# A change to a kernel

A Trainium2 kernel in raw Bass. Each change is traced through the code before it is run; then its result is given, and at the end why.

## The inputs

From the reference program:

~~~python
D_MODEL = 1024
BATCH = 1
SEQ = 512
DEPTH = 2
N_A_LAYERS = DEPTH // 2
N_B_LAYERS = DEPTH - N_A_LAYERS
CHUNK = 128
GMLP_WIDTH = 2 * D_MODEL
GMLP_GROUPS = 16
GMLP_GROUP_DIM = GMLP_WIDTH // GMLP_GROUPS
N_HEADS = 16
HEAD_DIM = D_MODEL // N_HEADS
Q_BLOCK = 128
FFN_HIDDEN = -(-8 * D_MODEL // (3 * 256)) * 256
EPS = 1e-6
DEPTH_2 = 1
D_PLE = 256
M_HEADS = 4
M_QK = 128
M_V = 256
M_WIDTH = M_HEADS * M_V
M_CHUNK = 64
CONV_W = 4
A_HEADS = 8
A_DH = 64
A_WIDTH = A_HEADS * A_DH
IDX_HEADS = 8
IDX_DH = 64
TOPK_MAX = 256
REL_BUCKETS = 32
REL_MAX_DIST = 128
D_MIX = M_WIDTH + A_WIDTH
PROJ_SIZES = [
    M_HEADS * M_QK,
    M_HEADS * M_QK,
    M_WIDTH,
    M_WIDTH,
    M_WIDTH,
    2 * M_HEADS,
    A_WIDTH,
    A_WIDTH,
    A_WIDTH,
    A_WIDTH,
    IDX_HEADS * IDX_DH,
    IDX_DH,
    IDX_HEADS,
]
PROJ_TOTAL = int(sum(PROJ_SIZES))
SPLIT_POINTS = [int(v) for v in np.cumsum(PROJ_SIZES)[:-1]]
_drawn_inputs = setup_inputs
def setup_inputs(seed=0):
    out = dict(first_inputs(seed))
    for name, value in second_inputs(seed + 1).items():
        if name != "x":
            out[name + "_2"] = value
    return out
def setup_inputs(seed=0):
    import zlib
    import numpy as np
    out = dict(_drawn_inputs(seed))
    spreads = {}
    factors = {'pre_mix_g': 2.991,
     'post_ffn_g': 2.735,
     'a_b_in': 8.0,
     'a_ln_g': 8.0,
     'a_ln_b': 48.082,
     'kv_ada_b': 7.92,
     'kv_norm_g': 3.852,
     'k_norm_g': 8.0,
     'b_q_norm_g': 6.575,
     'rel_bias_2': 3.218,
     'm_norm_2': 3.551}
    for name, (base, spread) in spreads.items():
        noise = np.random.default_rng([zlib.crc32(name.encode()), seed]).standard_normal(out[name].shape)
        drawn = base * np.exp(spread * noise) if base else spread * noise
        out[name] = __import__('jax').numpy.asarray(drawn.astype(out[name].dtype))
    for name, factor in factors.items():
        out[name] = (out[name] * factor).astype(out[name].dtype)
    return out
~~~

## The kernel

This version passes the check below. Parts that the changes do not touch are left out, as marked.

~~~python
from contextlib import ExitStack
import numpy as np
import concourse.bass as bass
from concourse import mybir
from concourse.alu_op_type import AluOpType as ALU
F32 = mybir.dt.float32
F32R = mybir.dt.float32r
ACT = mybir.ActivationFunctionType
ds = bass.ds
P = 128
T = 512
NB = T // P
D = 1024
DC = D // P
# ... lines 15 to 18 left out
NH, DH = 16, 64
MH, MQK, MV = 4, 128, 256
AH = 8
IH = 8
# ... lines 23 to 27 left out
COLS = 256
KU = 4
RING = 4
REL_BUCKETS, REL_MAX_DIST = 32, 128
ADA_PE = 2
ADA_SETUP = 8
ADA_PAIRS = ADA_SETUP - 2
ADA_WIDE = 1024
# ... lines 36 to 41 stand in the diff
REL_COPIES = 32
O_MQ, O_MV, O_MO, O_MZ = 0, 1024, 2048, 3072
O_IF, O_AQ, O_AV, O_AZ, O_IXQ, O_IXK, O_IXW = 4096, 4104, 5128, 5640, 6152, 6664, 6728
def distance_buckets():
# ... lines 46 to 83 left out
def build_program(nc, io):
    S = number_stages()
    ctx = ExitStack()
    with ctx:
        def sem(name):
            return ctx.enter_context(nc.semaphore(name))
# ... lines 90 to 97 left out
        K = 1024
# ... lines 99 to 133 left out
        inv_diag = place("inv_diag", [P, NB, P])
        gate_row = place("gate_row", [P, T])
        tmp = place("tmp", [P, 4, T])
        ada_acc = place("ada_acc", [P, 2, COLS])
        iw = place("iw", [P, NB, IH])
# ... lines 139 to 173 left out
        gate = place("gate", [P, DC, T], at=ph + 48 * K)
        fx = {
# ... lines 176 to 192 left out
        ixq = place("ixq", [P, 4, T], at=ph + 34 * K)
        ixk = place("ixk", [P, T], at=ph + 42 * K)
# ... lines 195 to 209 left out
        dx = {
# ... lines 211 to 221 left out
        ms = ctx.enter_context(nc.psum_tensor("ms", [P, T], F32))
        ada_ps = ctx.enter_context(nc.psum_tensor("ada_ps", [P, T], F32))
        aux = ctx.enter_context(nc.psum_tensor("aux", [P, 2, T], F32))
# ... lines 225 to 254 left out
        xw_ps, xw_read, iw_ps, ix_ps, ix_relu, ix_added = (sem(n) for n in (
# ... lines 256 to 271 left out
        fx.update(q=q_fox, k=k_fox, v=v_fox, pairs=NH // 2, toeplitz=False, rb_dmas=1, mb_free=None,
                  banks_free=((acc_read["act"], 2 + S["gate"].read0 + S["gate"].groups),))
        dx.update(q=aq, k=ak, v=av, pairs=AH // 2, toeplitz=True, rb_dmas=P // REL_COPIES, banks_free=(), mb_free=(m_s_ready, MH + 1))
        block = ctx.enter_context(nc.Block())
        def times(eng, n, body, unroll=False, first=0):
            if n - first <= 1 or unroll:
                for i in range(first, n):
                    body(i)
            else:
                with eng.Fori(first, n) as i:
                    body(i)
# ... lines 283 to 328 left out
        for st in STAGES:
            st.dmas = 2 if st.name.startswith("gu") else 1
        total = [0] * RING
        for st in STAGES:
# ... lines 333 to 351 left out
        def load_group(sp, name, i, j):
            st = S[name]
            for x in range(len(st.units[j])):
                load_unit(sp, st, src_of[name], i, j, x)
        def load_stage(sp, name, ada=None, unroll=False, skip=0):
            st = S[name]
            def group(i, j):
                load_group(sp, name, i, j)
                if ada:
                    ada(i, j)
            def body(i):
                group(i, 0)
                group(i, 1)
            if skip % 2:
                group(skip // 2, 1)
            first = (skip + 1) // 2
            if unroll or st.iters - first <= 1 or st.per_body % RING:
                for i in range(first, st.iters):
                    body(i)
            else:
                with sp.Fori(first, st.iters) as i:
                    body(i)
# ... lines 374 to 377 left out
        def bank(b):
            return acc[:, b // 2, b % 2, :]
        OUT_BANKS = [[bank(0), bank(1), bank(2), bank(3)], [aux[:, 0, :], aux[:, 1, :], ms[:], ada_ps[:]]]
# ... lines 381 to 388 stand in the diff
            return bank(at)[:, T - width:T] if s == NB - 1 else bank(at)[:, 0:width]
        XG_BANKS = [ms[:], ada_ps[:]]
        WIDTH = [P * (b + 1) for b in range(NB)]
        OFF = [sum(WIDTH[:b]) for b in range(NB)]
        TW = [P * (NB - s) for s in range(NB)]
        TOFF = [sum(TW[:s]) for s in range(NB)]
        T_BANKS = [(aux[:, 0, :], (0,)), (aux[:, 1, :], (1, 3)), (ms[:, T // 2:T], (2,))]
        S_BANKS = [[bank(0)[:, 0:P], bank(2)[:, 0:T // 2], bank(0)[:, P:T], bank(1)],
                   [bank(3)[:, 0:P], bank(2)[:, T // 2:T], bank(3)[:, P:T], ada_ps[:]]]
        S_PARTS = [[(0, 0), (0, 1), (1, 0), (2, 1)], [(2, 0), (1, 1), (3, 0), (3, 1)]]
        L_PARTS = [[(0, 0), (1, 0)], [(2, 0), (3, 0)], [(0, 1), (2, 1)], [(1, 1)], [(3, 1)]]
        L_ORDER = [p for part in L_PARTS for p in part]
        L_DONE = [4, 8]
        S_FREE = {(0, 0): 3, (0, 1): 6, (1, 0): 7, (2, 1): 6, (2, 0): 9, (1, 1): 10, (3, 0): 4, (3, 1): 8}
        S_READ = {(0, 0): 1, (1, 0): 3, (2, 0): 5, (3, 0): 7, (0, 1): 4, (2, 1): 4, (1, 1): 6, (3, 1): 8}
        PT_OFF = {0: 0, 1: T, 3: T + TW[1], 2: 2 * T}
        def attention_loop(eng, a, first, step, last):
            first()
# ... lines 407 to 426 stand in the diff
                        lo = (NB - 1 - b) * P if a["toeplitz"] else 0
# ... lines 428 to 436 stand in the diff
                for b, e in L_PARTS[part]:
                    n = L_ORDER.index((b, e))
                    if b == 0:
                        act.wait_ge(a["sum_read"], 2 * i + e + 1)
                    act.wait_ge(a["lg_ready"], 8 * i + n + 9)
                    cols = a["p"][:, e, OFF[b]:OFF[b] + WIDTH[b]]
# ... lines 443 to 448 left out
            def first():
                for part in range(3):
                    exps(0, part)
# ... lines 452 to 465 left out
        def attention_pe(pe, a):
            pe.nop().then_inc(a["t_ps"], 6)
            pe.nop().then_inc(a["o_ps"], 1)
            def scores(i, part):
                for b, e in S_PARTS[part]:
                    rows = slice(64 * e, 64 * e + 64)
                    pe.wait_ge(a["lg_ready"], 8 * i + S_FREE[b, e])
                    pe.matmul(S_BANKS[e][b], a["q"][rows, i, b * P:(b + 1) * P], a["k"][rows, i, 0:WIDTH[b]],
                              start=True, stop=True).then_inc(a["s_ps"], 1)
            def transposes(h):
                e = h % 2
                pe.wait_ge(a["e_ready"], 8 * (h // 2) + L_DONE[e])
# ... lines 478 to 516 left out
        def attention_dve(dve, a):
            dve.nop().then_inc(a["lg_ready"], 8)
            dve.nop().then_inc(a["pt_dve"], 2)
            dve.nop().then_inc(a["o_read"], 2)
            dve.nop().then_inc(a["sum_read"], 2)
            def soft(i, part):
                for b, e in L_PARTS[part]:
                    h = 2 * i + e
                    if b == 0:
                        dve.wait_ge(a["mb_ready"], h + 3)
# ... lines 527 to 530 left out
                    dve.tensor_tensor_reduce(a["p"][:, e, cols], S_BANKS[e][b], a["mb"][:, e, cols], -1.0, 3e38,
                                             ALU.add, ALU.min, negmax[:, e, b:b + 1]).then_inc(a["lg_ready"], 1)
# ... lines 533 to 539 left out
            def outputs(h, e):
                dve.wait_ge(a["o_ps"], h + 2)
                dve.tensor_tensor(a["o"][:, :, ds(h * 64, 64)], ms[:, 0:NB * 64].rearrange("p (b d) -> p b d", b=NB),
                                  rowinv[:, e, :].unsqueeze(2).broadcast_to([P, NB, 64]), ALU.mult).then_inc(a["o_read"], 1)
# ... lines 544 to 563 left out
        def lead(eng, name, split, epilogue, following, unroll=False, started=False):
            st = S[name]
            def body(i):
                if not (started and isinstance(i, int) and i == 0):
                    split(eng, st, i, 1)
                epilogue(st, i, 0)
                split(eng, st, i + 1, 0)
                epilogue(st, i, 1)
            first = 1 if started and st.iters > 1 else 0
            if first:
                body(0)
            times(eng, st.iters - 1, body, unroll or st.per_body % RING != 0, first)
            if not (started and st.iters == 1):
                split(eng, st, st.iters - 1, 1)
            epilogue(st, st.iters - 1, 0)
            if following:
                split(eng, S[following], 0, 0, slice(0, 2) if S[following].wide else slice(None))
            epilogue(st, st.iters - 1, 1)
# ... lines 582 to 589 left out
        def split_hi(act, st, i, j, units=slice(None)):
            for x, (_, nk) in list(enumerate(st.units[j]))[units]:
                s = slot_of(st, i, j, x)
                act.wait_ge(landed[s], landed_value(st, i, j, x))
                part = slice(0, KU if st.wide else nk)
                act.activation(w_hi[:, s, part, :], raw[:, s, part, :], ACT.Copy).then_inc(w_split_hi, 1)
        def split_lo(eng, st, i, j, units=slice(None)):
            for x, (_, nk) in list(enumerate(st.units[j]))[units]:
                s = slot_of(st, i, j, x)
                eng.wait_ge(w_split_hi, unit_no(st, i, j, x) + 1)
                part = slice(0, KU if st.wide else nk)
# ... lines 601 to 615 left out
        def _(sp):
# ... lines 617 to 633 left out
            sp.dma_start(b_in[:], io["a_b_in"][0:1, GW:2 * GW].broadcast_to([P, GW])).then_inc(b_in_in, 16)
# ... lines 635 to 647 left out
            load_stage(sp, "mlp_v", skip=2, unroll=True)
            load_stage(sp, "mlp_u", unroll=True)
# ... lines 650 to 656 left out
            load_out("mlp_out", {(0, 4): 16, (0, 6): 17, (1, 0): 18, (1, 2): 19})
            load_stage(sp, "gu0", lambda i, j: ada_slot_load(sp, 20 + 2 * i + j), unroll=True)
            load_out("down0", {(0, 4 + n): 42 + n for n in range(6)})
# ... lines 660 to 672 stand in the diff
            load_stage(sp, "ixq")
            sp.wait_ge(sw_zero, 2)
            for c, o, n in ((0, O_IXK, 64), (64, O_IXK, 64), (X_IF, O_IF, MH), (X_FG, O_IF + MH, MH), (X_IW, O_IXW, IH)):
                sp.dma_start(xw_raw[:, :, c:c + n], w2[:, o:o + n].rearrange("(k p) n -> p k n", p=P)).then_inc(xw_in, 16)
            sp.dma_start(one_hot[:], io["one_hot"]).then_inc(one_hot_in, 16)
            for name in ("mqk", "mv", "aqk", "av", "mo"):
                load_stage(sp, name)
            sp.wait_ge(row_u_ready, 1)
            for h in range(AH):
                st = S["mz"]
                load_unit(sp, st, src_of["mz"], h // 4, h // 2 % 2, h % 2)
                sp.dma_start(io["rel_u"][h:h + 1, 0:REL_COPIES, :], row_u[h:h + 1, :].unsqueeze(1).broadcast_to([1, REL_COPIES, UROW])) \
                    .then_inc(rel_u_out, 16)
            load_stage(sp, "az")
            load_group(sp, "mix_out", 0, 0)
# ... lines 688 to 694 left out
            sp.wait_ge(dx["lg_ready"], 4 * AH + 8)
            sp.dma_start(p_in[:], io["p_2"][0, 0].rearrange("(b p) d -> p b d", p=P)).then_inc(p_landed, 16)
            sp.wait_ge(x_ready, 16)
            sp.dma_start(gain_row[:], io["norm_final_2"].rearrange("(a d) -> a d", a=1).broadcast_to([P, D])).then_inc(p_landed, 16)
# ... lines 699 to 704 left out
        def _(act):
            act.nop().then_inc(acc_read["act"], 2)
# ... lines 707 to 713 left out
            act.activation(c_act[:], aux[:, 0, 0:DC], ACT.Silu).then_inc(c_ok, 1)
# ... lines 715 to 729 left out
            def first_squares(n, st):
                wait_sums(act, st, 0, 0)
                for b in range(NB):
                    act.activation(junk[:, 0:T], OUT_BANKS[0][b], ACT.Square, accum_out=square_sum[:, 0, b:b + 1])
                    act.drain()
                    act.nop().then_inc(sq_ready, 1)
            def output_block(n, st, b):
# ... lines 737 to 742 left out
                act.nop().then_inc(sq_ready, 1)
# ... lines 744 to 796 left out
            def squares_of_group(src, g):
                for b in range(NB):
                    act.activation(junk[:, b * COLS:(b + 1) * COLS], src[:, b, :], ACT.Square, accum_out=square_sum[:, g, b:b + 1])
                    if b % 2:
                        act.drain()
                        act.nop().then_inc(sq_ready, 1)
# ... lines 803 to 805 left out
            def hi_chunks(name, n, hi, k0=0, free=None):
                for k in range(k0, k0 + n):
# ... lines 808 to 811 left out
                    act.activation(hi[:, k, :], tmp[:, c % 4, :], ACT.Copy).then_inc(h_hi, 1)
# ... lines 813 to 821 left out
            def epi_v(st, i, j):
                act.wait_ge(v_added, 2 * i + j + 1)
                part = v[:, :, ds(COLS * (2 * i + j), COLS)]
                act.activation(part, part, ACT.Gelu_apprx_tanh).then_inc(v_gelu, 1)
# ... lines 826 to 831 left out
            for g in range(0, GC, V_PART):
                for b in range(NB // 2, NB):
                    part = v[:, b, g * P:(g + V_PART) * P]
                    act.activation(part, part, ACT.Identity, bias=ln_shift[:, b:b + 1], scale=small[:, 4 + b:5 + b]).then_inc(v_norm_act, 1)
# ... lines 836 to 849 left out
            def gu_epilogue(st, i, j):
                wait_sums(act, st, i, j)
                act.wait_ge(acc_read["dve"], st.read0 + 2 * i + j + 1)
                act.activation(tmp[:, j, :], sums(j)[:, 0, :], ACT.Silu).then_inc(sg_ready, 1)
# ... lines 854 to 868 left out
            def head_deviation(c):
                for m in range(2):
# ... lines 871 to 873 left out
                    act.activation(tmp[:, m, :], aux[:, m, :], ACT.Sqrt, bias=eps[:], scale=1.0 / DH).then_inc(hstd, 1)
# ... lines 875 to 912 left out
            output_stage(2, "fox_out", "gu1", "h3", 4, xs_fox, scol, mod[:, 88:96])
            lead(act, "gu1", split_hi, gu_epilogue, "down1", started=True)
            output_stage(3, "down1", "ixq", "h4", 2, xs_down, par_b[:, 72:80])
# ... lines 916 to 921 left out
            def ixq_epilogue(st, i, j):
                scaled_epilogue(ixq, 64.0 ** -0.5)(st, i, j)
                if j == 0:
                    act.wait_ge(xw_in, 16 * 5)
                    act.activation(xw_hi[:], xw_raw[:], ACT.Copy).then_inc(sw_split_hi, 1)
            lead(act, "ixq", split_hi, ixq_epilogue, "mqk", unroll=True, started=True)
            def conv_epilogue(st, i, j):
# ... lines 929 to 937 stand in the diff
                    act.wait_ge(conv_ready, t)
                else:
                    act.wait_ge(xpad_zero, 1)
                act.activation(xpad[:, :, 3:3 + T], sums(j), ACT.Copy).then_inc(acc_read["act"], 1)
                act.drain().then_inc(xpad_ready, 1)
                for m in range(2):
                    dst = mq[:, t + m, :] if t + m < MH else mk[:, t + m - MH, :]
                    act.wait_ge(conv_ready, t + m + 1)
                    act.activation(dst, tmp[:, 2 + m, :], ACT.Silu).then_inc(conv_used, 1)
            lead(act, "mqk", split_hi, conv_epilogue, "mv", unroll=True)
# ... lines 948 to 950 left out
            lead(act, "mv", split_hi, mv_epilogue, "aqk", unroll=True)
# ... lines 952 to 964 left out
            act.activation(gate_row[0:MH, :], gate_row[0:MH, :], ACT.Exp, scale=-1.0).then_inc(em_ready, 1)
            def mz_epilogue(st, i, j):
# ... lines 967 to 970 left out
                act.activation(tmp[:, 2:4, :], sums(j), ACT.Silu).then_inc(acc_read["act"], 1)
                act.drain().then_inc(mz_ready, 1)
            lead(act, "mz", split_hi, mz_epilogue, "az", unroll=True)
            act.nop().then_inc(m_e_ready, 1)
            act.nop().then_inc(hm_sq, 1)
# ... lines 976 to 987 left out
            def head_squares(h):
# ... lines 989 to 994 left out
                act.nop().then_inc(hm_sq, 1)
# ... lines 996 to 1010 left out
            lead(act, "mix_out", split_hi, mix_epilogue, "ple", unroll=True)
            hi_chunks("pt", 2, pt_hi)
            def ple_epilogue(st, i, j):
                if j == 0:
# ... lines 1015 to 1018 left out
                    act.activation(tmp[:, 0:2, :], sums(0), ACT.Sigmoid).then_inc(sg_ready, 1)
                else:
                    if i == st.iters - 1:
                        act.activation(warm[:], eps[:], ACT.Sqrt)
                    act.wait_ge(x_ready, 16 + i + 1)
                    squares_of_group(x_tok[:, :, i * COLS:(i + 1) * COLS], i)
            lead_ple(act, split_hi, ple_epilogue)
# ... lines 1026 to 1031 stand in the diff
            pool.memset(head_ones[:], 0.0)
            pool.memset(tri[:], 0.0)
            pool.memset(tri_t[:], 0.0)
            pool.memset(sel[:], 0.0)
            pool.drain()
            for half in range(2):
                pool.memset(head_ones[64 * half:64 * half + 64, 64 * half:64 * half + 64], 1.0)
# ... lines 1039 to 1048 left out
            def lo_chunks(name, n, hi, lo, k0=0):
                for k in range(k0, k0 + n):
                    c = CH[name] + k
                    pool.wait_ge(h_hi, c + 1)
                    pool.tensor_tensor(lo[:, k, :], tmp[:, c % 4, :], hi[:, k, :].bitcast(F32), ALU.subtract).then_inc(h_ready, 1)
# ... lines 1054 to 1058 left out
            def lo_block(name, b):
                for half in range(2):
                    c = CH[name] + 2 * b + half
                    part = slice(4 * half, 4 * half + 4)
                    pool.wait_ge(h_hi, c + 1)
                    pool.tensor_tensor(hl[:, part, tokens_of(b)], block_chunk(c), hh[:, part, tokens_of(b)].bitcast(F32), ALU.subtract).then_inc(h_ready, 1)
# ... lines 1065 to 1071 left out
            def nothing(st, i, j):
# ... lines 1073 to 1090 left out
            pool.nop().then_inc(act_ready, 2)
            def gu_epilogue(st, i, j):
                f = 2 * i + j
                pool.wait_ge(a_hi, (FC if st.name == "gu1" else 0) + f + 1)
                pool.tensor_tensor(act_lo[:, ds(f, 1), :], tmp[:, 2 + j:3 + j, :], act_hi[:, ds(f, 1), :].bitcast(F32),
                                   ALU.subtract).then_inc(act_ready, 1)
            lead(pool, "gu0", split_lo, gu_epilogue, "down0", started=True)
            output_stage("down0", "k", "hkv", 2)
            pool.memset(wf_raw[:], 0.0).then_inc(sw_zero, 1)
            pool.memset(fx["mask"][:], 0.0)
            pool.drain()
            for b in range(NB):
                pool.tensor_copy(fx["mask"][:, OFF[b] + b * P:OFF[b] + (b + 1) * P], tri[:])
            pool.drain()
            lead(pool, "k", split_lo, nothing, "v", unroll=True, started=True)
            pool.wait_ge(sw_split_hi, 1)
            pool.tensor_tensor(wf_lo[:], wf_raw[:], wf_hi[:].bitcast(F32), ALU.subtract).then_inc(sw_split, 1)
# ... lines 1108 to 1116 stand in the diff
            output_stage("down1", "ixq", "h4", 2)
            pool.wait_ge(w_used, S["ixq"].unit0 + RING)
            pool.memset(xw_raw[:], 0.0).then_inc(sw_zero, 1)
            def split_xw(st, i, j):
# ... lines 1121 to 1123 left out
            lead(pool, "ixq", split_lo, split_xw, "mqk", unroll=True, started=True)
            for name, following in (("mqk", "mv"), ("mv", "aqk"), ("aqk", "av"), ("av", "mo"), ("mo", "mz")):
                lead(pool, name, split_lo, nothing, following, unroll=True)
            def mz_epilogue(st, i, j):
                t = 4 * i + 2 * j
                pool.wait_ge(mz_ready, t // 2 + 1)
                for m in range(2):
                    pool.tensor_tensor(ogate[:, t + m, :], ogate[:, t + m, :], tmp[:, 2 + m, :], ALU.mult).then_inc(ogate_ready, 1)
# ... lines 1132 to 1138 stand in the diff
                if g:
                    lo_chunks("xg", 2, hh, hl, 2 * g - 2)
                if g == st.groups - 1:
                    lo_chunks("xg", 2, hh, hl, 2 * g)
            lead(pool, "mix_out", split_lo, mix_epilogue, "ple", unroll=True)
            lo_chunks("pt", 2, pt_hi, pt_lo)
            lead_ple(pool, split_lo, nothing)
        @block.tensor
        def _(pe):
            pe.nop().then_inc(w_used, RING)
            def products(out, pairs, first, last, check=False):
                for n, (w, x) in enumerate(pairs):
                    ins = pe.matmul(out, w, x, start=first and n == 0, stop=last and n == len(pairs) - 1, skip_group_check=check)
                return ins
            def gemm(name, hi, lo, ready, ready0, after=None, unroll=False, second=None, before_chunk=None, n=None):
                st = S[name]
                before = STAGES[STAGES.index(st) - 1] if st.group0 else None
                def body(i):
                    for j in range(2):
                        pe.wait_ge(acc_read[st.reader], st.read0 + 2 * i + j + 1)
                        if before and before.reader != st.reader:
                            pe.wait_ge(acc_read[before.reader], before.read0 + before.groups + j + 1)
                        a_hi, a_lo, a_ready, a_ready0 = second if second and j else (hi, lo, ready, ready0)
                        kc = st.kchunks[j]
                        for x, (k0, nk) in enumerate(st.units[j]):
                            s = slot_of(st, i, j, x)
                            pe.wait_ge(w_split, unit_no(st, i, j, x) + 1)
                            for kk in range(nk):
                                k = k0 + kk
                                if before_chunk:
                                    before_chunk(i, j, k)
                                pe.wait_ge(a_ready, a_ready0 + k + 1)
                                if st.token_major:
                                    for b in range(NB):
                                        blk = slice(b * P, (b + 1) * P)
                                        wh, wl = w_hi[:, s, kk, :], w_lo[:, s, kk, :]
                                        ins = products(sums_tok(j)[:, b, :], ((a_hi[:, k, blk], wh), (a_hi[:, k, blk], wl), (a_lo[:, k, blk], wh)),
                                                       k == 0 and b % 2 == 0, k == kc - 1, True)
                                else:
                                    for m in range(2):
                                        col = slice(m * P, (m + 1) * P)
                                        wh, wl = w_hi[:, s, kk, col], w_lo[:, s, kk, col]
                                        ins = products(sums(j)[:, m, :], ((wh, a_hi[:, k, :]), (wh, a_lo[:, k, :]), (wl, a_hi[:, k, :])),
                                                       k == 0, k == kc - 1)
                            ins.then_inc(w_used, 1)
                        if after:
                            after(i, j)
# ... lines 1186 to 1197 left out
            def first_pair(st, before, hi, lo, ready, ready0, after, before_chunk, n):
                for half in range(2):
                    tokens = slice(2 * P * half, 2 * P * (half + 1))
                    for j in range(2):
# ... lines 1202 to 1205 left out
                        pe.wait_ge(ready, ready0 + 4 + 4 * half)
# ... lines 1207 to 1296 left out
            def ada_column(step, par):
                pe.wait_ge(ada_ready, step - ADA_PAIRS + 1)
                column_sums(ada_ps[:, 2 * par:2 * par + 2], ada_acc[:, par, :]).then_inc(ada_sum, 1)
# ... lines 1300 to 1331 left out
            pe.transpose(aux[:, 0, 0:DC], c_row[:], ident[0:DC, 0:DC]).then_inc(c_ps, 1)
# ... lines 1333 to 1412 left out
            def head_squares(c):
                for t in (c, c + 1):
# ... lines 1415 to 1417 left out
                    pe.matmul(aux[:, t % 2, :], head_ones[:], sq[:, t % 2, :], start=True, stop=True).then_inc(hs_ps, 1)
# ... lines 1419 to 1452 left out
            pe.wait_ge(fx["o_read"], NH + 2)
            for k in range(DC):
                to_features(fx["o"], k, og_ps, CH["og"] + k, CH["og"])
            gemm_out(2, "fox_out", lambda k, b: og_hi[:, k, tokens_of(b)], lambda k, b: og_lo[:, k, tokens_of(b)], h_ready, CH["og"])
# ... lines 1457 to 1461 left out
            gemm("ixq", hh, hl, h_ready, CH["h4"], unroll=True, n=3)
            pe.wait_ge(sw_split, 2)
            for n in range(2):
                for k in range(DC):
                    wh, wl = xw_hi[:, k, n * P:(n + 1) * P], xw_lo[:, k, n * P:(n + 1) * P]
                    ins = products(aux[:, n, :], ((wh, hh[:, k, :]), (wh, hl[:, k, :]), (wl, hh[:, k, :])), k == 0, k == DC - 1)
            ins.then_inc(xw_ps, 1)
            def indexer_beside(i, j, k):
                if (i, j, k) == (0, 0, 1):
                    pe.wait_ge(xw_read, 1)
                    rows_iw = slice(X_IW - P, X_IW - P + IH)
# ... lines 1473 to 1491 stand in the diff
            pe.wait_ge(gates_in, 64)
            pe.wait_ge(ix_relu, 3 * IH)
            pe.matmul(aux[0:AH, 0, :], rel[:], one_hot[:, 0:T], start=True, stop=True)
            pe.matmul(aux[0:AH, 1, 0:UROW - T], rel[:], one_hot[:, T:UROW], start=True, stop=True).then_inc(u_ps, 1)
# ... lines 1496 to 1500 left out
            pe.nop().then_inc(qk_ps, 1)
            pe.nop().then_inc(num_ps, 1)
            pe.wait_ge(em_ready, 1)
            pe.wait_ge(row_u_ready, 1)
            for n, src in enumerate((sq[0:MH, 0, :], gate_row[0:MH, :])):
                for b in range(NB):
                    c = (n * NB + b) * MH
                    ins = pe.matmul(ada_ps[:, c:c + MH], src[:, b * P:(b + 1) * P], ident[0:MH, 0:MH], start=True, stop=True)
            ins.then_inc(mt_ps, 1)
            pe.wait_ge(mt_ready, 1)
            def head_gates(h):
                pe.wait_ge(gb_ready, h + 1)
                pe.matmul(ms[:], sel[:, h, :], inv_diag[0:MH].rearrange("p b t -> p (b t)"), start=True, stop=True).then_inc(gb_ps, 1)
# ... lines 1514 to 1543 left out
            pe.wait_ge(dx["o_read"], AH + 2)
# ... lines 1545 to 1573 left out
        def _(dve):
            dve.nop().then_inc(acc_read["dve"], 2)
            dve.nop().then_inc(ada_used, 2)
# ... lines 1577 to 1592 left out
            def wide_finish(q):
                dve.wait_ge(ada_sum, ADA_SETUP - ADA_PAIRS + q + 1)
                cols = slice(2 * ADA_SETUP + DC * q, 2 * ADA_SETUP + DC * (q + 1))
                dve.tensor_tensor(mod[:, cols], ada_ps[:, 0:DC], par_a[:, cols], ALU.add).then_inc(ada_col, 1)
# ... lines 1597 to 1619 left out
            def normed(name, col, shift=None, keep=False, kept=None, kept_sem=None):
                for k in range(DC):
# ... lines 1622 to 1632 left out
                    dve.tensor_scalar(tmp[:, c % 4, :], src, col[:, k:k + 1], shift[:, k:k + 1] if shift is not None else None,
                                      ALU.mult, ALU.add if shift is not None else ALU.bypass).then_inc(t_ready, 1)
            def gain_diagonal(gain, gate_col):
                dve.tensor_tensor(bcol[:], gate_col, gain, ALU.mult)
                dve.drain()
                dve.tensor_tensor(gain_row[:].rearrange("p (k n) -> p k n", k=DC), ident[:].unsqueeze(1).broadcast_to([P, DC, P]),
                                  bcol[:].unsqueeze(2).broadcast_to([P, DC, P]), ALU.mult).then_inc(bdiag_ready, 1)
# ... lines 1640 to 1652 left out
            def first_products(n):
# ... lines 1654 to 1656 left out
                dve.tensor_scalar(square_sum[:, 2, :], square_sum[:, 0, :], 1.0 / D, EPS, ALU.mult, ALU.add).then_inc(sum_ready, 1)
            def output_tail(n, name, dst, col, shift=None, keep=False):
                def update(b):
# ... lines 1660 to 1665 left out
                    for g in range(2):
                        part = x_tok[:, b, g * T:(g + 1) * T]
# ... lines 1668 to 1694 left out
                def low_part(b):
                    for half in range(2):
                        c = CH[name] + 2 * b + half
                        part = slice(4 * half, 4 * half + 4)
                        dve.wait_ge(h_hi, c + 1)
                        dve.wait_ge(h_ready, c)
                        dve.tensor_tensor(hl[:, part, tokens_of(b)], XB_BANKS[b][half].rearrange("p (k n) -> p k n", k=4),
                                          hh[:, part, tokens_of(b)].bitcast(F32), ALU.subtract).then_inc(h_ready, 1)
# ... lines 1703 to 1718 left out
            for s in range(ADA_PE, ADA_SETUP):
                if s == ADA_PE + 2:
                    inverse_deviation(0)
                    dve.tensor_tensor(inv_diag[:], ident[:].unsqueeze(1).broadcast_to([P, NB, P]),
                                      small[:, 4:8].unsqueeze(2).broadcast_to([P, NB, P]), ALU.mult).then_inc(diag_ready, 1)
# ... lines 1724 to 1753 left out
            def v_epilogue(st, i, j):
# ... lines 1755 to 1761 left out
                dve.tensor_tensor(v[:, :, c:c + COLS], sums_tok(j), b_in[:, c:c + COLS].unsqueeze(1).broadcast_to([P, NB, COLS]),
                                  ALU.add).then_inc(acc_read["dve"], 1)
# ... lines 1764 to 1787 left out
            for g in range(0, GC, V_PART):
                for b in range(NB // 2):
                    part = v[:, b, g * P:(g + V_PART) * P]
                    dve.tensor_scalar(part, part, moments[:, b, 0:1], small[:, 4 + b:5 + b], ALU.subtract, ALU.mult).then_inc(v_norm, 1)
            def mixed_pair(p):
                for g in (2 * p, 2 * p + 1):
# ... lines 1794 to 1796 left out
                    dve.scalar_tensor_tensor(tmp[:, c % 4, :].rearrange("p (b t) -> p b t", b=NB), aux[:, g % 2, :].rearrange("p (b t) -> p b t", b=NB),
                                             par_c[:, 34 + g:35 + g], q_bias[:, g:g + 1, :].broadcast_to([P, NB, P]),
                                             ALU.mult, ALU.add).then_inc(mix_read, 1)
                dve.wait_ge(acc_read["act"], S["mlp_u"].read0 + p + 3)
                dve.drain()
                for g in (2 * p, 2 * p + 1):
                    c = CH["y"] + g
                    dve.tensor_tensor(tmp[:, c % 4, :], tmp[:, c % 4, :], u[:, g, :], ALU.mult).then_inc(t_ready, 1)
# ... lines 1805 to 1816 left out
            def gated(st, l, i, j):
# ... lines 1818 to 1821 left out
                dve.tensor_tensor(tmp[:, 2 + j, :], sums(j)[:, 1, :], tmp[:, j, :], ALU.mult).then_inc(acc_read["dve"], 1)
                dve.drain()
                dve.tensor_copy(act_hi[:, ds(f, 1), :], tmp[:, 2 + j:3 + j, :]).then_inc(a_hi, 1)
# ... lines 1825 to 1838 left out
            def head_norm(dst, gain, c0):
                for k in range(DC):
# ... lines 1841 to 1844 left out
                    dve.scalar_tensor_tensor(dst[:, k, :], dst[:, k, :], gain, tmp[:, c % 2, :], ALU.mult, ALU.mult).then_inc(kq_ready, 1)
# ... lines 1846 to 1859 left out
            dve.tensor_scalar(gl_f[:, 0, :], aux[0:NH, 0, :], kvbf[:], None, ALU.add).then_inc(f_read, 1)
# ... lines 1861 to 1867 left out
            for k in range(DC):
# ... lines 1869 to 1871 left out
                dve.tensor_tensor(tmp[:, c % 4, :], aux[:, k % 2, :], gate[:, k, :], ALU.mult).then_inc(t_ready, 1)
# ... lines 1873 to 1884 left out
            dve.tensor_copy(ixk[:], aux[:, 0, :])
            rows_iw = slice(X_IW - P, X_IW - P + IH)
            dve.tensor_scalar(sq[rows_iw, 0, :], aux[rows_iw, 1, :], IH ** -0.5, None, ALU.mult)
            for m, c in enumerate((X_IF, X_FG)):
                dve.tensor_copy(sq[0:MH, m, :], aux[c - P:c - P + MH, 1, :])
# ... lines 1890 to 1893 left out
            dve.tensor_copy(iw[:].rearrange("p b h -> p (b h)"), ms[:, 0:NB * IH])
            dve.drain()
            def add_head(n):
                b, h = 1 + n // IH, n % IH
# ... lines 1898 to 1907 stand in the diff
                if t >= 2:
                    dve.wait_ge(conv_used, t - 1)
                out = tmp[:, 2 + m, :]
                dve.tensor_scalar(out, xpad[:, m, 0:T], par_c[:, t:t + 1], None, ALU.mult)
                for w in range(1, 4):
                    dve.drain()
                    ins = dve.scalar_tensor_tensor(out, xpad[:, m, w:w + T], par_c[:, 8 * w + t:8 * w + t + 1], out, ALU.mult, ALU.add)
                ins.then_inc(conv_ready, 1)
            for g in range(S["mqk"].groups):
                for n in range(IX_STEP * g, IX_STEP * (g + 1)):
# ... lines 1918 to 1925 left out
            for b in range(1, NB):
                part = score[:, OFF[b] - P:OFF[b] - P + WIDTH[b]]
# ... lines 1928 to 1956 left out
            dve.tensor_tensor(gate_row[0:MH, :], run_max, sq[0:MH, 1, :], ALU.add).then_inc(fg_ready, 1)
            dve.nop().then_inc(gb_ready, 1)
            dve.wait_ge(mt_ps, 1)
            dve.tensor_copy(mt[:].rearrange("p n b h -> p (n b h)"), ada_ps[:, 0:2 * NB * MH]).then_inc(mt_ready, 1)
            dve.drain()
            def head_decays(h):
# ... lines 1963 to 1966 left out
                dve.tensor_tensor(tmp[:, 1, :].rearrange("p (b t) -> p b t", b=NB), tmp[:, 0, :].rearrange("p (b t) -> p b t", b=NB),
                                  tri_t[:].unsqueeze(1).broadcast_to([P, NB, P]), ALU.add).then_inc(gb_ready, 1)
# ... lines 1969 to 1974 left out
            def head_outputs(h):
# ... lines 1976 to 1983 left out
                dve.reciprocal(m_stat[:, 1, ds(h, 1), :].rearrange("p a b -> p (a b)"), den).then_inc(r_ready, 1)
# ... lines 1985 to 1988 left out
            dve.nop().then_inc(hm_ready, 1)
            dve.nop().then_inc(m_s_ready, 1)
# ... lines 1991 to 2000 left out
            def head_scales():
# ... lines 2002 to 2006 left out
                for b in range(NB):
                    part = hm[:, b, :].rearrange("p (h d) -> p h d", h=MH)
# ... lines 2009 to 2012 left out
            for k in range(12):
# ... lines 2014 to 2019 left out
                else:
                    dve.tensor_tensor(tmp[:, c % 4, :], aux[:, k % 2, :], az[:, k - 8, :], ALU.mult).then_inc(t_ready, 1)
            st = S["mix_out"]
            def x_chunk(k):
# ... lines 2024 to 2026 left out
                dve.tensor_copy(tmp[:, c % 4, :], XG_BANKS[k % 2]).then_inc(t_ready, 1)
            for g in range(st.groups):
                wait_sums(dve, st, g // 2, g % 2)
                part = x_tok[:, :, g * COLS:(g + 1) * COLS]
                dve.tensor_tensor(part, part, sums_tok(g % 2), ALU.add).then_inc(acc_read["dve"], 1)
# ... lines 2032 to 2035 left out
            for k in range(2):
# ... lines 2037 to 2039 left out
                dve.tensor_copy(tmp[:, c % 4, :], aux[:, k, :]).then_inc(t_ready, 1)
            st = S["ple"]
            for i in range(st.iters):
                dve.wait_ge(sg_ready, 2 * FC + i + 1)
                dve.nop().then_inc(acc_read["dve"], 1)
                dve.drain()
                wait_sums(dve, st, i, 1)
                dve.tensor_tensor(tmp[:, 2:4, :], sums(1), tmp[:, 0:2, :], ALU.mult).then_inc(acc_read["dve"], 1)
                dve.drain()
                part = x_tok[:, :, i * COLS:(i + 1) * COLS]
                dve.tensor_tensor(part, part, tmp[:, 2:4, :].rearrange("p a (b n) -> p (a b) n", b=2), ALU.add).then_inc(x_ready, 1)
# ... lines 2051 to 2059 left out
def kernel(**inputs):
# ... lines 2061 to 2065 left out
    io = {}
    for name, a in arrays.items():
        io[name.removesuffix("_2") if name in ("w_ple_2", "w_ple_gate_2") else name] = \
            nc.dram_tensor(f"in_{name}", a.shape, F32, kind="ExternalInput").ap()
    io["out"] = nc.dram_tensor("out", (1, T, D), F32, kind="ExternalOutput").ap()
    io["fox_nd"] = nc.dram_tensor("fox_nd", (NH, T), F32, kind="Internal").ap()
    io["rel_u"] = nc.dram_tensor("rel_u", (AH, P, UROW), F32, kind="Internal").ap()
# ... lines 2073 to 2075 left out
~~~

## The check

Each version is built for the chip and then run in the instruction-level simulator with its race detector on. The run must end, and the outputs must be finite and agree with the reference within bounds. A version can fail by a data race, a semaphore race, a deadlock, NaN or inf, wrong values, a read of memory that it has not written, or a refusal by the build. The simulator fills memory that was never written with NaN and refuses most reads of bytes that still belong to an earlier tile. The race detector takes semaphore waits and drains, with what follows from them, as order. Queue order serves between TensorE's matmuls and transposes, except in the row-tile case below; on another engine it does not order a compute instruction's write after an earlier compute instruction's read, whatever the distance. It also counts as data races, when nothing orders them, two engines on one PSUM bank and 32-partition quadrant, reads included; two matmuls from different row tiles of one tiling mode into one bank and quadrant; and two Pool instructions in which different Q7 cores both read or both write the same 16 partitions, the cores being counted from each operand's start partition. A wait on an engine's compute instruction covers its earlier compute instructions. Most reads of SBUF or PSUM bytes last written under another tensor's name are refused, padding included.

## Change 1, to the kernel above

~~~diff
--- before.py
+++ after.py
@@ -36,6 +36,7 @@
 ADA_WIDES = 12
 ADA_SLOTS = 48
 IX_STEP = 6
+IX_CHUNKS = 2
 V_PART = 4
 TAIL = 4
 UROW = 640
@@ -381,8 +382,6 @@
         GAIN_BANKS = [(aux[:, 0, :], aux[:, 1, :])] * 2 + [(ms[:], ada_ps[:]), (aux[:, 0, :], aux[:, 1, :])]
         XB_BANKS = [(bank(0), aux[:, 0, :]), (bank(1), aux[:, 1, :]), (aux[:, 0, :], aux[:, 1, :]), (ms[:], ada_ps[:])]
         XT_BANKS = [ms[:], aux[:, 0, :], aux[:, 1, :], bank(2), bank(3)]
-        IX_BANKS = [aux[:, 0, :], aux[:, 1, :], ms[:], ada_ps[:]]
-        IX_HOMES = [tmp[:, 0, :], tmp[:, 1, :], inv_diag[:].rearrange("p b t -> p (b t)"), gate_row[:]]
         M_BANKS = [aux[:, 0, :], aux[:, 1, :], ada_ps[:], bank(3)]
         def qk_part(s):
             at, width = (0, 1, 2, 1)[s], P * (NB - s)
@@ -407,20 +406,21 @@
             with eng.Fori(1, a["pairs"]) as i:
                 step(i)
             last(2 * a["pairs"])
-        def attention_sp(sp, a, source):
+        def attention_sp(sp, a, source, pairs=None):
             def body(i):
                 for e in range(2):
                     sp.wait_ge(a["mb_ready"], 2 * i + e + 1)
                     for rows, ap in source(2 * i + e):
                         sp.dma_start(a["rb"][rows, e, :], ap).then_inc(a["rb_in"][e], 16)
-            times(sp, a["pairs"], body, unroll=a["toeplitz"])
-        def attention_pool(pool, a):
-            pool.nop().then_inc(a["mb_ready"], 2)
+            for i in pairs or range(a["pairs"]):
+                body(i)
+        def attention_pool(pool, a, part):
             def body(i):
                 for e in range(2):
                     h = 2 * i + e
                     pool.wait_ge(a["rb_in"][e], 16 * a["rb_dmas"] * (i + 1))
-                    pool.wait_ge(a["lg_ready"], 8 * i + L_DONE[e])
+                    if not (isinstance(i, int) and i == 0):
+                        pool.wait_ge(a["lg_ready"], 8 * i + L_DONE[e])
                     if isinstance(h, int) and h == 1 and a["mb_free"]:
                         pool.wait_ge(*a["mb_free"])
                     for b in range(NB):
@@ -428,9 +428,11 @@
                         last = pool.tensor_tensor(a["mb"][:, e, OFF[b]:OFF[b] + WIDTH[b]], a["rb"][:, e, lo:lo + WIDTH[b]],
                                                   a["mask"][:, OFF[b]:OFF[b] + WIDTH[b]], ALU.add)
                     last.then_inc(a["mb_ready"], 1)
-            body(0)
-            with pool.Fori(1, a["pairs"]) as i:
-                body(i)
+            if part == 0:
+                body(0)
+            else:
+                with pool.Fori(1, a["pairs"]) as i:
+                    body(i)
         def attention_act(act, a):
             act.nop().then_inc(a["pt_act"], 1)
             def exps(i, part):
@@ -660,13 +662,18 @@
             load_stage(sp, "k")
             sp.wait_ge(sw_zero, 1)
             sp.dma_start(wf_raw[:, :, 0:NH], io["kv_w"][:, 2 * D:2 * D + NH].rearrange("(k p) n -> p k n", p=P)).then_inc(wf_in, 16)
-            for name in ("v", "q", "gate"):
+            for name in ("v", "q"):
                 load_stage(sp, name)
+            load_group(sp, "gate", 0, 0)
             sp.wait_ge(fox_d_ready, 1)
             sp.dma_start(io["fox_nd"], gl_f[:, 4, :]).then_inc(fox_nd_out, 16)
+            load_group(sp, "gate", 0, 1)
             sp.wait_ge(fox_nd_out, 16)
+            forget_row = lambda h: [(slice(0, P), io["fox_nd"][ds(h, 1), :].broadcast_to([P, T]))]
+            attention_sp(sp, fx, forget_row, range(1))
+            load_stage(sp, "gate", skip=2, unroll=True)
             load_group(sp, "fox_out", 0, 0)
-            attention_sp(sp, fx, lambda h: [(slice(0, P), io["fox_nd"][ds(h, 1), :].broadcast_to([P, T]))])
+            attention_sp(sp, fx, forget_row, range(1, fx["pairs"]))
             load_stage(sp, "fox_out", skip=1)
             load_stage(sp, "gu1")
             load_stage(sp, "down1")
@@ -929,9 +936,9 @@
                 for n in range(IX_STEP * (2 * i + j), IX_STEP * (2 * i + j + 1)):
                     w = WIDTH[1 + n // IH]
                     act.wait_ge(ix_ps, n + 1)
-                    if n >= 4:
-                        act.wait_ge(ix_added, n - 3)
-                    act.activation(IX_HOMES[n % 4][:, 0:w], IX_BANKS[n % 4][:, 0:w], ACT.Relu).then_inc(ix_relu, 1)
+                    if n >= 2:
+                        act.wait_ge(ix_added, n - 1)
+                    act.activation(tmp[:, n % 2, 0:w], aux[:, n % 2, 0:w], ACT.Relu).then_inc(ix_relu, 1)
                 wait_sums(act, st, i, j)
                 t = 4 * i + 2 * j
                 if t >= 2:
@@ -1026,6 +1033,8 @@
             deviation(4)
         @block.gpsimd
         def _(pool):
+            for a in (fx, dx):
+                pool.nop().then_inc(a["mb_ready"], 2)
             pool.memset(eps[:], EPS)
             pool.memset(ones[:], 1.0)
             pool.memset(ident[:], 0.0)
@@ -1108,9 +1117,12 @@
             lead(pool, "v", split_lo, nothing, "q", unroll=True)
             lo_chunks("h2", DC, hh, hl)
             lead(pool, "q", split_lo, nothing, "gate", unroll=True)
-            lead(pool, "gate", split_lo, nothing, "fox_out", unroll=True)
+            def first_masks(st, i, j):
+                if (i, j) == (1, 0):
+                    attention_pool(pool, fx, 0)
+            lead(pool, "gate", split_lo, first_masks, "fox_out", unroll=True)
             split_lo(pool, S["fox_out"], 0, 0, slice(2, 4))
-            attention_pool(pool, fx)
+            attention_pool(pool, fx, 1)
             lo_chunks("og", DC, og_hi, og_lo)
             output_stage("fox_out", "gu1", "h3", 4)
             lead(pool, "gu1", split_lo, gu_epilogue, "down1", started=True)
@@ -1132,7 +1144,8 @@
             lead(pool, "mz", split_lo, mz_epilogue, "az", unroll=True)
             lead(pool, "az", split_lo, nothing, "mix_out", unroll=True)
             pool.wait_ge(dmask_ready, 1)
-            attention_pool(pool, dx)
+            attention_pool(pool, dx, 0)
+            attention_pool(pool, dx, 1)
             lo_chunks("mix", 12, mix_hi, mix_lo)
             def mix_epilogue(st, i, j):
                 g = 2 * i + j
@@ -1473,19 +1486,16 @@
                     for b in range(NB):
                         ins = pe.transpose(ms[:, b * IH:(b + 1) * IH], sq[rows_iw, 0, b * P:(b + 1) * P], ident[rows_iw, rows_iw])
                     ins.then_inc(iw_ps, 1)
-                if (i, j, k) == (0, 0, 3):
+                if (i, j, k) == (0, 0, DC - IX_CHUNKS):
                     pe.wait_ge(acc_read["act"], S["mqk"].read0 + 2)
-                if k % 2 == 0 or k == 1:
-                    return
-                n0 = IX_STEP * (2 * i + j) + k - 3
-                for n in (n0, n0 + 1):
+                per_chunk = IX_STEP // IX_CHUNKS
+                n0 = IX_STEP * (2 * i + j) + per_chunk * (k - (DC - IX_CHUNKS))
+                for n in range(n0, n0 + per_chunk if k >= DC - IX_CHUNKS else n0):
                     b, h = 1 + n // IH, n % IH
                     half = slice(64 * (h % 2), 64 * (h % 2) + 64)
-                    if n == 2:
-                        pe.wait_ge(ix_added, 1)
-                    if n >= 4:
-                        pe.wait_ge(ix_relu, n - 3)
-                    pe.matmul(IX_BANKS[n % 4][:, 0:WIDTH[b]], ixq[half, h // 2, b * P:(b + 1) * P], ixk[half, 0:WIDTH[b]],
+                    if n >= 2:
+                        pe.wait_ge(ix_relu, n - 1)
+                    pe.matmul(aux[:, n % 2, 0:WIDTH[b]], ixq[half, h // 2, b * P:(b + 1) * P], ixk[half, 0:WIDTH[b]],
                               start=True, stop=True).then_inc(ix_ps, 1)
             gemm("mqk", hh, hl, h_ready, CH["h4"], unroll=True, before_chunk=indexer_beside)
             pe.wait_ge(one_hot_in, 16)
@@ -1898,10 +1908,10 @@
                 part = score[:, OFF[b] - P:OFF[b] - P + WIDTH[b]]
                 dve.wait_ge(ix_relu, n + 1)
                 if h == 0:
-                    dve.tensor_scalar(part, IX_HOMES[n % 4][:, 0:WIDTH[b]], iw[:, b, h:h + 1], None, ALU.mult).then_inc(ix_added, 1)
+                    dve.tensor_scalar(part, tmp[:, n % 2, 0:WIDTH[b]], iw[:, b, h:h + 1], None, ALU.mult).then_inc(ix_added, 1)
                 else:
                     dve.drain()
-                    dve.scalar_tensor_tensor(part, IX_HOMES[n % 4][:, 0:WIDTH[b]], iw[:, b, h:h + 1], part, ALU.mult, ALU.add).then_inc(ix_added, 1)
+                    dve.scalar_tensor_tensor(part, tmp[:, n % 2, 0:WIDTH[b]], iw[:, b, h:h + 1], part, ALU.mult, ALU.add).then_inc(ix_added, 1)
             def convolve(t):
                 m = t % 2
                 dve.wait_ge(xpad_ready, t // 2 + 1)
~~~

### Trace

1. Hunks in order.
   - `IX_CHUNKS = 2` is new.
   - `IX_BANKS` and `IX_HOMES` go. They were four PSUM banks (aux 0, aux 1, ms, ada_ps) and four SBUF homes (tmp 0, tmp 1, inv_diag, gate_row).
   - `attention_sp` gains `pairs` and is always a Python loop.
   - `attention_pool` loses its nop, takes `part`, and drops the `lg_ready` wait for pair 0.
   - SP splits the gate load around the fox_nd store and the first rb loads.
   - ACT relus go to `tmp[:, n % 2]` from `aux[:, n % 2]`.
   - Pool issues both `mb_ready` nops at its start.
   - `first_masks` runs in the gate lead. dx calls both parts in a row.
   - PE index matmuls move to chunks 6 and 7.
   - DVE `add_head` reads tmp.

2. Index matmul numbering. `per_chunk` is 6 // 2 = 3. In group (0,0), k = 6 gives n0 = 0 and n = 0, 1, 2, while k = 7 gives n = 3, 4, 5. For k = 0, n0 is -18, and `range(n0, n0)` is empty. The last group g = 3 gives 18..20 and 21..23, so 24 heads in all, equal to `3 * IH` in the kept wait. For n = 23, b is 3 and h is 7, which is in range. The kk loop of `gemm` reaches k = 7, because h4 has 8 chunks.

3. Are the two banks reused safely? PE waits `ix_relu >= n - 1` for n >= 2. At n = 2 that is 1, so relu 0 has finished reading aux 0. At n = 23 it is 22, so relu 21 has finished aux 1. ACT waits `ix_ps >= n + 1` before reading. No two engines therefore meet on one bank for these accesses.

4. Are the homes reused safely? ACT waits `ix_added >= n - 1`. At n = 2 that is 1, which is add 0, the reader of tmp 0. At n = 23 it is 22, which is add 21. DVE waits `ix_relu >= n + 1`. The convolution writes `tmp[:, 2 + m]`, disjoint from lanes 0 and 1. Lanes 0 and 1 were already the homes of n = 0 and 1, so their first overwrite is not new. It is preceded on PE by the wait `acc_read["act"] >= S["mqk"].read0 + 2`, now at k = 6, directly before the first matmul. That wait also covers ACT's writes of ixq.

5. Row tiles: h odd uses rows 64-127 and h even rows 0-63. Because IH is 8, the parities of n and h agree, so aux 0 always sees the lower tile and aux 1 the upper. No bank receives two row tiles from these matmuls. The gemm's own matmuls go to the acc sums.

6. Which waits went with the removed lines? `pe.wait_ge(ix_added, 1)` at n == 2 protected ms, which holds the iw transposes that DVE copies out. Indexer matmuls no longer write ms. A later PE user follows `ix_relu >= 24`. Relu 23 itself waited for `ix_added >= 22`, and DVE's `tensor_copy(iw...)` from ms precedes those adds, with a drain. The ordering is transitive. The first use of aux keeps the wait on `xw_read` at k = 1.

7. Can the tighter ring deadlock during mqk? ACT's lead splits group 1 before epilogue 0. mqk has 2 units per group and the ring has 4 slots, so group 1 needs only slots of the group before group 0. PE stops at n = 2 in k = 6 of group 0 until ACT reaches epilogue 0, and ACT can do so. Relu 2 waits for add 0, whose DVE loop starts each group with its adds as printed. The convolve waits on `xpad_ready`, raised after that group's relus. A middle group, g = 2, waits at n = 12 for relu 10, which belongs to group 1. The chain moves.

8. SP gate loads. Groups (0,0) and (0,1) are loaded singly. `load_stage("gate", skip=2)` then gives skip % 2 = 0 and first = 3 // 2 = 1, and loads (1,0) and (1,1). Gate has D / 256 = 4 groups, so each loads once. `range(1)` is truthy, so `pairs or ...` takes it, and `range(1, 8)` covers the rest. `ds(h, 1)` with an int h is a plain slice.

9. Does SP now stall too early? It waits on `fox_d_ready` after gate (0,0) and before (0,1). If DVE's decay work needed ACT after ACT's split of gate (0,1), a cycle would close. The ACT lines 875-912 and DVE lines 1861-1884 are left out, so this cannot be followed further. The printed part shows `f_read` on DVE before the gate multiplication.

10. First masks on Pool. In the gate lead, body(0) does split (0,1), epi (0,0), split (1,0), epi (0,1). Then come split (1,1) and epi (1,0), where `first_masks` fires exactly once. It waits `rb_in[e] >= 16`. SP issued both rb loads before gate (1,0), after `mb_ready >= 1` and `>= 2`, which the start nops meet. No wait points back. In part 1 at i = 1, `rb_in >= 32` and `lg_ready >= 12` = 8 (nop) + 4. SP waits `mb_ready >= 3`, meaning mask 0 has consumed rb. DVE waits `mb_ready >= h + 3`, and the count is unchanged.

11. Does dropping `lg_ready` for pair 0 lose a data order? Inside attention nothing has read mb before pair 0, so the wait ordered only against earlier owners of those bytes. The fx mask was filled and drained by Pool after down0, so its read is ordered. The addresses of fx mb and rb (lines 176-192) are left out. SP's gate (0,1) load can come only after the ring frees the q units, and `fox_d_ready` adds DVE progress. gate itself is at `ph + 48 * K`. No printed line shows an overlap.

12. For dx, the nop now precedes everything, so SP's rb loads no longer wait for Pool to pass `dmask_ready`. Is rb free by then? SP still comes after `row_u_ready`, the az load and mix_out's (0,0) load. Lines 211-221 and 688-694 are left out. mb for h = 0 follows `dmask_ready`, and h = 1 follows `mb_free = (m_s_ready, MH + 1)`, which protects exactly the second half from earlier DVE work. That guard has its own meaning once the `lg_ready` wait is gone. An overlap of mb's first half with live data is not shown.

13. Semaphores: `mb_ready` is raised only by Pool, first +2 at the start, then one per head in queue order. SP's threshold 1 or 2 can be met only by the nop. No wait has a second producer.

14. Weighing: the indexer ring is closed on every wait, and the counts of the split attention agree. The riskiest new access is the early write of rb and of mb pair 0 into reused SBUF. The printed guards for it include `sp.wait_ge(fox_d_ready, 1)`, `sp.wait_ge(row_u_ready, 1)`, `pool.wait_ge(dmask_ready, 1)` and `mb_free`. The placements are unseen, so a data race there stays the main risk, ahead of a stall at `fox_d_ready`. The forecast is a pass.

Verdict before the run: it passes the check (chance of passing: 64 in 100).

### Result

The version passed the check. It also gave the right result on a Trainium2 chip.

## Why change 1 passed

A near version deadlocked:

~~~text
DeadlockException: Deadlock detected!
simulate(): machine quiescent with 21 timeline(s) still parked — deadlock:
  core 0 I-16029: parked on SemWait { wait: SyncWait { sync_type: semaphore, id: 228, ant_name: Some("fox_mb_ready"), wait_mode: sem_ge_imm, wait_value: Some(3), wait_reg: None }, receive_overhead_ns: 11 }
  core 0 I-2028: parked on SemWait { wait: SyncWait { sync_type: semaphore, id: 102, ant_name: Some("w_landed2"), wait_mode: sem_ge_imm, wait_value: Some(752), wait_reg: None }, receive_overhead_ns: 8 }
[cut]
~~~

From that version to this one:

~~~diff
--- before.py
+++ after.py
@@ -420,5 +420,6 @@
                     h = 2 * i + e
                     pool.wait_ge(a["rb_in"][e], 16 * a["rb_dmas"] * (i + 1))
-                    pool.wait_ge(a["lg_ready"], 8 * i + L_DONE[e])
+                    if not (isinstance(i, int) and i == 0):
+                        pool.wait_ge(a["lg_ready"], 8 * i + L_DONE[e])
                     if isinstance(h, int) and h == 1 and a["mb_free"]:
                         pool.wait_ge(*a["mb_free"])
@@ -429,5 +430,4 @@
                     last.then_inc(a["mb_ready"], 1)
             if part == 0:
-                pool.nop().then_inc(a["mb_ready"], 2)
                 body(0)
             else:
@@ -1034,4 +1034,6 @@
         @block.gpsimd
         def _(pool):
+            for a in (fx, dx):
+                pool.nop().then_inc(a["mb_ready"], 2)
             pool.memset(eps[:], EPS)
             pool.memset(ones[:], 1.0)
~~~

The fragile place is the gate load that SP now issues in two halves. The order there is `load_group(sp, "gate", 0, 1)`, `attention_sp(sp, fx, forget_row, range(1))`, then `load_stage(sp, "gate", skip=2, unroll=True)`. The middle call waits for `mb_ready` at 1 and 2, so gate (1,0) is loaded only after the +2.

Pool reaches `first_masks` at epilogue (1,0), after splitting gate (1,0). In the near version `pool.nop().then_inc(a["mb_ready"], 2)` sat inside part 0, past that split. The cycle, read from the code: SP waits for Pool's nop, Pool for ACT's split, ACT for the load, and the load stands behind SP's wait. Here the nops are the first instructions of the Pool program, so nothing precedes them.

The message fits. `w_landed2` at 752 is likely ACT waiting in `split_hi` for a gate unit that was never loaded. `fox_mb_ready` at 3 is likely DVE at `h + 3` for head 0, whose mask Pool never made; the message names neither engine, and SP's own park is in the cut part. The diff also drops pair 0's `lg_ready` wait. A DVE parked at `h + 3` is already past its nop that raises `lg_ready` by 8, so that wait did not close the cycle. The deciding rule comes from the code: a signal must not stand behind work that needs what the signal releases.

The trace in hindsight. The forecast was right. Step 10 decided it: the rb loads precede gate (1,0), "which the start nops meet", and "No wait points back". Step 13 adds that thresholds 1 or 2 can be met only by the nop. No step's reasoning is false; step 9 only misstates that all of DVE lines 1861-1884 are left out, for lines 1868 and 1872, the loop head and the gate multiplication, are printed. Steps 9, 11 and 12 rested on left-out lines: the stall at `fox_d_ready`, the placement of fx mb and rb, and that of the dx buffers. The pass settles those doubts for the simulator, and the right result on the chip agrees.

To carry over. When a stage's loads are split around a semaphore wait on the issuing engine, find the instruction that raises that semaphore and check that it does not come after work that needs the loads behind the wait.
